# A change to a kernel

A Trainium2 kernel in raw Bass. Each change is traced through the code before it is run; then its result is given, and at the end why.

## The inputs

From the reference program:

~~~python
D_MODEL = 1024
BATCH = 1
SEQ = 1024
DEPTH = 2
N_MIXERS = 4
EPS = 1e-6
D_FF = -(-8 * D_MODEL // (3 * 256)) * 256
GLA_HEADS = 4
GLA_DK = D_MODEL // (2 * GLA_HEADS)
GLA_DV = D_MODEL // GLA_HEADS
GLA_GATE_RANK = 16
GLA_TAU = 16.0
GLA_CHUNK = 64
GLA_IN = 2 * GLA_HEADS * GLA_DK + 2 * GLA_HEADS * GLA_DV + GLA_GATE_RANK
GMLP_D_FFN = 6 * D_MODEL
GMLP_HALF = GMLP_D_FFN // 2
GMLP_GROUPS = 8
GMLP_CHUNK = 128
CONV_WIDTH = 31
NSA_HEADS = 16
NSA_KV_HEADS = 4
NSA_HEAD_DIM = D_MODEL // NSA_HEADS
NSA_CMP_BLOCK = 32
NSA_CMP_STRIDE = 16
NSA_CMP_HIDDEN = 256
NSA_SEL_BLOCK = 64
NSA_TOP_N = 16
NSA_WINDOW = 512
NSA_Q_BLOCK = 128
NSA_IN = NSA_HEADS * NSA_HEAD_DIM + 6 * NSA_KV_HEADS * NSA_HEAD_DIM + 3 * NSA_HEADS
kernel_name = 'hybrid_gla_gmlp_conformer_nsa_trunk'
~~~

The reference program's inputs, by name, type and shape:

~~~text
x: float32 [1, 1024, 1024]
norm_mix: float32 [2, 1024]
norm_ffn: float32 [2, 1024]
norm_final: float32 [1024]
w_ffn_gate: float32 [2, 1024, 2816]
w_ffn_up: float32 [2, 1024, 2816]
w_ffn_down: float32 [2, 2816, 1024]
a_w_in: float32 [1, 1024, 3088]
a_w_gate2: float32 [1, 16, 512]
a_b_gate: float32 [1, 512]
a_g_norm: float32 [1, 256]
a_w_out: float32 [1, 1024, 1024]
b_w_in: float32 [1, 1024, 6144]
b_b_in: float32 [1, 6144]
b_ln_g: float32 [1, 3072]
b_ln_b: float32 [1, 3072]
b_w_s: float32 [1, 8, 128, 128]
b_b_s: float32 [1, 8, 128]
b_w_out: float32 [1, 3072, 1024]
c_w_pw1: float32 [0, 1024, 2048]
c_b_pw1: float32 [0, 2048]
c_w_dw: float32 [0, 31, 1024]
c_b_dw: float32 [0, 1024]
c_ln_g: float32 [0, 1024]
c_ln_b: float32 [0, 1024]
c_w_pw2: float32 [0, 1024, 1024]
c_b_pw2: float32 [0, 1024]
d_w_in: float32 [0, 1024, 2608]
d_pe_k: float32 [0, 32, 64]
d_w_ck1: float32 [0, 2048, 256]
d_w_ck2: float32 [0, 256, 64]
d_pe_v: float32 [0, 32, 64]
d_w_cv1: float32 [0, 2048, 256]
d_w_cv2: float32 [0, 256, 64]
d_w_out: float32 [0, 1024, 1024]
~~~

## The kernel

This version passes the check below. Parts that the changes do not touch are left out, as marked.

~~~python
from contextlib import ExitStack
import numpy as np
import concourse.bass as bass
from concourse import mybir
F32 = mybir.dt.float32
FR = mybir.dt.float32r
U8 = mybir.dt.uint8
ALU = mybir.AluOpType
ACT = mybir.ActivationFunctionType
P = 128
EPS = 1e-6
BANK = 512
# ... lines 13 to 15 left out
LEVELS = [64, 32, 16, 8, 4, 2, 1]
class WeightBlocks:
    def __init__(self, phases):
        self.phase, self.slot, self.landed, self.before = {}, [], [], []
        value, last = [0] * STAGES, [0] * STAGES
# ... lines 21 to 29 left out
    def at(self, name, i, b):
        first, per = self.phase[name]
# ... lines 32 to 38 left out
def trunk_kernel(nc, x, norm_mix, norm_ffn, norm_final, w_ffn_gate, w_ffn_up, w_ffn_down,
# ... lines 40 to 42 left out
    _, S, D = x.shape
    F = w_ffn_gate.shape[2]
    KT = D // P
    TT = S // P
    HALVES = S // BANK
    H = GLA_HEADS
    DK, DV = D // (2 * H), D // H
    RANK = a_w_gate2.shape[1]
    o_k, o_v, o_g, o_a = H * DK, 2 * H * DK, 2 * H * DK + H * DV, 2 * H * DK + 2 * H * DV
    CH = P
    E = b_w_out.shape[1]
    G = b_w_s.shape[1]
    GC = E // G
# ... lines 56 to 60 left out
    x_d = x.rearrange("b (t p) d -> (b t) p d", p=P)
    out_d = out.rearrange("b (t p) d -> (b t) p d", p=P)
# ... lines 63 to 73 left out
    with ExitStack() as top:
        def make(stack, name, shape, dt=F32):
            return stack.enter_context(nc.sbuf_tensor(name, shape, dt))
        def sb(name, shape, dt=F32):
            return make(top, name, shape, dt)
        def sem(name):
            return top.enter_context(nc.semaphore(name))
        ps = top.enter_context(nc.psum_tensor("ps", [P, 8, BANK], F32))
# ... lines 82 to 85 left out
        x_hi = sb("x_hi", [P, KT, S], FR)
        x_lo = sb("x_lo", [P, KT, S], FR)
        ident = sb("ident", [P, P])
        gain_bc = sb("gain_bc", [P, D])
# ... lines 90 to 93 left out
        gla = ExitStack()
        def ga(name, shape, dt=F32):
            return make(gla, name, shape, dt)
# ... lines 97 to 108 stand in the diff
        qk = ga("qk", [P, 2 * H, CH])
        al_c = ga("al_c", [RANK, CH])
        log_a = ga("log_a", [P, H * DK])
        bcum = ga("bcum", [P, H * CH])
        ebuf = ga("ebuf", [P, 2, H * CH])
        zbuf = ga("zbuf", [P, 2, H * CH])
        att = ga("att", [P, H, CH])
# ... lines 116 to 127 stand in the diff
        b_gate = ga("b_gate", [1, H * DK])
        ones = ga("ones", [1, P])
        eb_last = ga("eb_last", [P, H])
        ostat = ga("ostat", [P, 3, H])
        w_hi_more = ga("w_hi_more", [P, 8 * 2 * BANK - RING], FR)
        w_lo_more = ga("w_lo_more", [P, 8 * 2 * BANK - RING], FR)
        gla.close()
        resid = sb("resid", [P, TT, D])
        work = sb("work", [P, 2, D])
# ... lines 137 to 143 left out
        vn = sb("vn", [P, TT, GC])
# ... lines 145 to 151 left out
        st_all = sb("st_all", [P, TT, G, 6])
        mv = sb("mv", [P, TT, 2])
        dev = sb("dev", [P, TT])
        staged = [sem(f"staged_{s}") for s in range(STAGES)]
        w_hi_done, w_lo_done = sem("w_hi_done"), sem("w_lo_done")
# ... lines 157 to 163 stand in the diff
        al_ready, al_copied, al_stored = sem("al_ready"), sem("al_copied"), sem("al_stored")
        proj_ready, qk_copied, v_copied = sem("proj_ready"), sem("qk_copied"), sem("v_copied")
        evac_stored = [sem(f"evac_stored_{s}") for s in range(4)]
        al_ld, xc_ld, qk_ld, v_ld, y_moved = (sem(n) for n in ("al_ld", "xc_ld", "qk_ld", "v_ld", "y_moved"))
        z_ready, g_ready, cum_ready, y_turned, level_ready, k_turned, o_ready, s_ready = (
            sem(n) for n in ("z_ready", "g_ready", "cum_ready", "y_turned", "level_ready", "k_turned",
                             "o_ready", "s_ready"))
        z_abs, z_exp, z_soft, bcum_done, exp_done, q_exp, k_exp, last_exp, g_silu, k_dec_t_done, o_sq, o_root, \
            y_hi_done = (sem(n) for n in (
                "z_abs", "z_exp", "z_soft", "bcum_done", "exp_done", "q_exp", "k_exp", "last_exp", "g_silu",
                "k_dec_t_done", "o_sq", "o_root", "y_hi_done"))
        q_scaled, log_a_done, z_done, level_kept, qk_decayed, state_done, o_inv, y_done, y_lo_done = (
            sem(n) for n in ("q_scaled", "log_a_done", "z_done", "level_kept", "qk_decayed", "state_done",
                             "o_inv", "y_done", "y_lo_done"))
        exponent_done, g_gained = sem("exponent_done"), sem("g_gained")
        xr_ld = [sem(f"xr_ld_{s}") for s in range(2)]
        ao_ready, ao_added = sem("ao_ready"), sem("ao_added")
        f_names = ("gate_ready", "up_ready", "down_ready", "silu_done", "h_hi_done", "prod_done", "h_lo_done",
                   "down_added")
        fsem = [{n: sem(f"{n}_{layer}") for n in f_names} for layer in range(2)]
        bias_ld = [sem(f"bias_ld_{s}") for s in range(2)]
        gv_ready, gv_biased, gv_gelu, gv_stat, gv_kept, mv_done, dev_done, inv_done = (
            sem(n) for n in ("gv_ready", "gv_biased", "gv_gelu", "gv_stat", "gv_kept", "mv_done", "dev_done",
                             "inv_done"))
        gv_stored = [sem(f"gv_stored_{s}") for s in range(4)]
        ws_ld, bu_ld, ln_ld, vn_ld = (sem(n) for n in ("ws_ld", "bu_ld", "ln_ld", "vn_ld"))
        ws_turned, ws_masked = sem("ws_turned"), sem("ws_masked")
        gu_ready, sv_ready, go_ready, gu_gelu, m_hi_done, sv_biased, m_done, m_lo_done, go_added = (
# ... lines 192 to 198 stand in the diff
        def ring(main, more, at, n):
            return main[:, at:at + n] if at < RING else more[:, at - RING:at - RING + n]
# ... lines 201 to 206 left out
        def k4(ap):
            return ap.rearrange("p (k t) -> p k t", k=4)
        def tile(t):
            return slice(t * P, (t + 1) * P)
        def half(h):
            return slice(h * BANK, (h + 1) * BANK)
        def of(i, per, k):
            return i * per + k
# ... lines 215 to 257 left out
        def load_block(sp, name, i, b):
            slot, _, _, before = blocks.at(name, i, b)
            wait(sp, w_lo_done, before)
            for col, n, source in src(name, i, b):
                sp.dma_start(stage[:, slot, col:col + n], source).then_inc(staged[slot], 16)
# ... lines 263 to 266 left out
        def cut_hi(act, name, i, b, used):
            slot, landed, _, _ = blocks.at(name, i, b)
            at, n = place(name, b)
            wait(act, staged[slot], landed)
            if used is not None:
                wait(act, used[0], used[1])
            nc.scalar.activation(w_hi(at, n), stage[:, slot, 0:n], ACT.Copy).then_inc(w_hi_done, 1)
        def cut_lo(pool, name, i, b):
            slot, _, count, _ = blocks.at(name, i, b)
# ... lines 276 to 285 left out
        def norm_square(act, n, t, source, slot):
            nc.scalar.activation(slot, source, ACT.Square,
                                 accum_out=stats[:, n, 0, t:t + 1]).then_inc(squared[n], 1)
            act.wait_ge(squared[n], t + 1)
            nc.scalar.activation(stats[:, n, 1, t:t + 1], stats[:, n, 0, t:t + 1], ACT.Sqrt,
                                 bias=eps_col[:, 0:1], scale=1.0 / D).then_inc(rooted[n], 1)
        def norm_apply(dve, n, t, source, slot):
            dve.wait_ge(rooted[n], t + 1)
            nc.vector.reciprocal(stats[:, n, 2, t:t + 1], stats[:, n, 1, t:t + 1]).then_inc(inverted[n], 1)
            dve.wait_ge(inverted[n], t + 1)
# ... lines 296 to 319 stand in the diff
        q_all, k_all = qk_flat[:, 0:H * CH], qk_flat[:, H * CH:2 * H * CH]
        NL = len(LEVELS)
        NC = S // CH
        vb, vg, v_bias = vn[:, 0:2, :], vn[:, 2:6, :], vn[:, 6:8, :]
        def loop(eng, n, body):
            body(0, False)
            with eng.Fori(1, n - 1) as i:
                body(i, False)
            body(n - 1, True)
# ... lines 329 to 346 stand in the diff
            sp.dma_start(causal[:, :], causal_matrix).then_inc(const_ld, 16)
            sp.dma_start(gnorm_bc[:, :], a_g_norm[0].partition_broadcast(P)).then_inc(const_ld, 16)
            sp.dma_start(w_gate2[:, :], a_w_gate2[0]).then_inc(const_ld, 16)
            sp.dma_start(b_gate[:, :], a_b_gate).then_inc(const_ld, 16)
            def chunk_loads(col, which):
                cols = bass.ds(col, CH)
                if which == "al":
                    sp.dma_start(al_c[:, :], al_d[:, cols]).then_inc(al_ld, 16)
                elif which == "xc":
                    sp.dma_start(f32(xc_hi[:, :, :]), f32(x_hi[:, :, cols])).then_inc(xc_ld, 16)
                    sp.dma_start(f32(xc_lo[:, :, :]), f32(x_lo[:, :, cols])).then_inc(xc_ld, 16)
# ... lines 358 to 361 left out
            for m in range(4):
# ... lines 363 to 365 left out
                if m == 3:
                    sp.wait_ge(turned[0], 2 * TT)
                    sp.wait_ge(x_lo_done[0], 2 * TT)
# ... lines 369 to 371 left out
                for j in range(8):
# ... lines 373 to 379 left out
                    else:
                        sp.wait_ge(v_copied, 8 * (m // 2) + j + 1)
                        dst = v_d[tile(j), half(m // 2)]
                    sp.dma_start(dst, evac[:, q % 4, :]).then_inc(evac_stored[q % 4], 16)
                    if q == 25:
                        for s in range(4):
                            sp.wait_ge(evac_stored[s], 16 * 6)
                        chunk_loads(0, "qk")
            for s in range(4):
                sp.wait_ge(evac_stored[s], 16 * 8)
# ... lines 390 to 394 left out
            def move_y(c, col):
                sp.wait_ge(y_lo_done, of(c, 2, 2))
                cols = bass.ds(col, CH)
                sp.dma_start(f32(x_hi[:, :, cols]), f32(y_hi[:, :, :])).then_inc(y_moved, 16)
                sp.dma_start(f32(x_lo[:, :, cols]), f32(y_lo[:, :, :])).then_inc(y_moved, 16)
            def chunk(c, last):
                before, after = at((c - 1) * CH), at((c + 1) * CH)
                if not isinstance(c, int) or c > 0:
                    move_y(c - 1, before)
                if not last:
# ... lines 405 to 409 left out
                    sp.wait_ge(z_done, of(c, NL, NL))
                    sp.wait_ge(level_ready, of(c, NL + 1, 1))
# ... lines 412 to 414 left out
            def residual(t):
                sp.dma_start(resid[:, t, :], x_d[t]).then_inc(xr_ld[t // 3 > 0], 16)
# ... lines 417 to 425 left out
            sp.wait_ge(g_ready, 2 * NC)
            residual(0)
            residual(1)
            sp.wait_ge(qk_decayed, 2 * NC - 1)
            sp.wait_ge(z_done, NL * NC)
            sp.wait_ge(level_ready, (NL + 1) * (NC - 1) + 1)
# ... lines 432 to 434 left out
            sp.wait_ge(o_ready, 2 * NC)
# ... lines 436 to 442 left out
            sp.wait_ge(normed[0], TT)
            sp.dma_start(gain_bc[:, :], norm_ffn[0].partition_broadcast(P)).then_inc(gain_ld, 16)
# ... lines 445 to 455 left out
            sp.wait_ge(normed[1], TT)
            sp.dma_start(gain_bc[:, :], norm_mix[1].partition_broadcast(P)).then_inc(gain_ld, 16)
# ... lines 458 to 464 left out
            def gv(i, last):
                for par in range(2):
                    for j in range(4):
# ... lines 468 to 473 left out
                        else:
                            load_block(sp, "gp", 0, 2 * j)
                            load_block(sp, "gp", 0, 2 * j + 1)
# ... lines 477 to 480 left out
                    if not last:
                        sp.wait_ge(gv_biased, of(i, 16, 8 * par + 8))
# ... lines 483 to 491 stand in the diff
            def small_loads(g):
                sp.dma_start(ws_raw[:, :], b_w_s[0, bass.ds(g, 1)].rearrange("g t s -> t (g s)")).then_inc(ws_ld, 16)
                sp.dma_start(b_u[:, :], b_b_in[0, bass.ds(g * GC, GC)].rearrange("(e p) -> p e", p=P),
                             allow_slow_non_contiguous=True).then_inc(bu_ld, 16)
                sp.dma_start(bs_bc[:, :], b_b_s[0, bass.ds(g, 1)].rearrange("g t -> (g t)").partition_broadcast(P)
                             ).then_inc(bu_ld, 16)
            def v_loads(g):
                for t in range(TT):
                    sp.dma_start(vn[:, t, :], u_d[bass.ds(g, 1), t, :, :].rearrange("g p c -> p (g c)")
                                 ).then_inc(vn_ld, 16)
                wait(sp, vn_done, of(g, TT, 0))
                cols = bass.ds(g * GC, GC)
# ... lines 504 to 509 stand in the diff
            v_loads(0)
            def gp(g, last):
                for b in range(8, 14):
                    load_block(sp, "gp", g, b)
                if not last:
# ... lines 515 to 518 left out
                    for b in range(8):
                        load_block(sp, "gp", g + 1, b)
                else:
                    for b in range(8):
                        load_block(sp, "ffn1", 0, b)
            loop(sp, G, gp)
            sp.wait_ge(normed[3], TT)
            sp.dma_start(gain_bc[:, :], norm_final.partition_broadcast(P)).then_inc(gain_ld, 16)
# ... lines 527 to 535 stand in the diff
            nc.gpsimd.memset(eps_col[:, :], EPS).then_inc(consts_set, 1)
            for b in range(8):
                cut_lo(pool, "gla", 0, b)
# ... lines 539 to 541 left out
            for b in range(8, 40):
                cut_lo(pool, "gla", 0, b)
            def chunk(c, last):
                pool.wait_ge(bcum_done, c + 1)
                for n, b in enumerate(LEVELS):
                    bv, ev = level(bcum[:, :], b), level(ebuf[:, n % 2, :], b)
                    edge = bv[:, :, 0, b - 1:b].to_broadcast([P, H * CH // (2 * b), b])
                    wait(pool, z_done, of(c, NL, max(n - 1, 0)))
# ... lines 550 to 579 left out
            def gv(i, last):
# ... lines 581 to 608 left out
            loop(pool, G, gp)
            ffn_cuts(1, None)
        @block.scalar
# ... lines 612 to 620 stand in the diff
                if t >= 1:
                    norm_hi(act, 0, t - 1)
            norm_hi(act, 0, TT - 1)
            act.wait_ge(wa_ld, 16)
            nc.scalar.activation(wa_hi[:, :, :], wa_stage[:, :, :], ACT.Copy).then_inc(wa_hi_done, 1)
            def exp_abs(c):
                act.wait_ge(z_ready, c + 1)
                wait(act, log_a_done, of(c, 1, 0))
                nc.scalar.activation(soft[:, :], ps[:, 2, :], ACT.Abs).then_inc(z_abs, 1)
                act.wait_ge(z_abs, c + 1)
                nc.scalar.activation(soft[:, :], soft[:, :], ACT.Exp, scale=-1.0).then_inc(z_exp, 1)
            def softplus(c):
                act.wait_ge(z_exp, c + 1)
                nc.scalar.activation(soft[:, :], soft[:, :], ACT.Ln, bias=1.0).then_inc(z_soft, 1)
            for m in range(4):
                for j in range(8):
# ... lines 637 to 639 left out
                    if m % 2 == 0:
                        q = 8 * m + j
                        act.wait_ge(proj_ready, q + 1)
                        wait(act, evac_stored[q % 4], 16 * (q // 4))
                        nc.scalar.activation(evac[:, q % 4, :], ps[:, 4 + q % 4, :], ACT.Copy).then_inc(qk_copied, 1)
# ... lines 645 to 649 left out
            act.wait_ge(al_ld, 16)
            exp_abs(0)
            softplus(0)
            def turn_hi(c):
                wait(act, y_moved, of(c, 32, 0))
                for b in range(2):
                    act.wait_ge(y_turned, of(c, 2, b + 1))
                    nc.scalar.activation(y_hi[:, 4 * b:4 * b + 4, :], k4(ps[:, 6 + b, :]), ACT.Copy
                                         ).then_inc(y_hi_done, 1)
# ... lines 659 to 664 stand in the diff
                def expo(n):
                    act.wait_ge(exponent_done, of(c, NL, n + 1))
                    nc.scalar.activation(ebuf[:, n % 2, :], ebuf[:, n % 2, :], ACT.Exp).then_inc(exp_done, 1)
                expo(0)
                expo(1)
                if first:
                    for b in range(8):
                        cut_hi(act, "gla", 0, 40 + b, gla_used(3))
# ... lines 673 to 676 left out
                if not last:
                    exp_abs(c + 1)
# ... lines 679 to 687 stand in the diff
                        nc.scalar.activation(k_dec[:, h, :], bcum[:, tile(h)], ACT.Exp, scale=-1.0,
# ... lines 689 to 695 stand in the diff
                    cumulated(c + 1)
                wait(act, y_turned, of(c, 2, 0))
# ... lines 698 to 700 left out
                if not last:
                    act.wait_ge(k_turned, c + 1)
                    wait(act, s_ready, of(c, 2, 0))
                    nc.scalar.activation(k_dec_t[:, :, :], k4(ps[:, 2, :]), ACT.Copy).then_inc(k_dec_t_done, 1)
                    act.wait_ge(log_a_done, c + 2)
                else:
                    for b in range(48, 56):
                        cut_hi(act, "gla", 0, b, gla_used(4))
                for h in range(H):
                    act.wait_ge(o_ready, of(c, 2, h // 2 + 1))
                    nc.scalar.activation(soft[:, 0:DV], ps[:, 6 + h // 2, (h % 2) * DV:(h % 2 + 1) * DV],
                                         ACT.Square, accum_out=ostat[:, 0, h:h + 1]).then_inc(o_sq, 1)
# ... lines 713 to 720 stand in the diff
            for b in range(56, 64):
                cut_hi(act, "gla", 0, b, gla_used(5))
            for t in range(TT + 2):
                if t < TT:
                    act.wait_ge(ao_added, TT + t + 1)
                    wait(act, turned[1], 2 * (t - 1))
                    norm_square(act, 1, t, resid[:, t, :], work[:, t % 2, :])
# ... lines 728 to 732 left out
            def ffn_act(layer, n, after):
                s, name = fsem[layer], f"ffn{layer}"
                before = (go_ready, 16 * G) if layer else gla_used(7)
                def step(i, last):
# ... lines 737 to 751 left out
                    for t in range(TT + (2 if after else 0)):
                        if t < TT:
                            act.wait_ge(s["down_added"], 16 * i + 2 * t + 2)
                            if after:
                                wait(act, turned[n], 2 * (t - 1))
                                if t < 4:
# ... lines 758 to 765 stand in the diff
            ffn_act(0, 2, "gv")
            def gv(i, last):
# ... lines 768 to 787 left out
            def gp(g, last):
# ... lines 789 to 804 left out
                for t in range(TT + 2):
                    if t < TT:
# ... lines 807 to 809 left out
                        if t < 3:
                            cut_hi(act, "ffn1", 0, 2 * t, (gu_ready, 6 * G))
                            cut_hi(act, "ffn1", 0, 2 * t + 1, (gu_ready, 6 * G))
                    if t == TT:
                        cut_hi(act, "ffn1", 0, 6, (go_ready, 16 * G))
                        cut_hi(act, "ffn1", 0, 7, (go_ready, 16 * G))
                    if t >= 2:
                        norm_hi(act, 3, t - 2)
            loop(act, G, gp)
            ffn_act(1, 4, None)
# ... lines 820 to 831 stand in the diff
                nc.vector.scalar_tensor_tensor(out=log_a[:, :], in0=ps[:, 2, :], scalar=0.0, in1=soft[:, :],
                                               op0=ALU.min, op1=ALU.subtract).then_inc(log_a_done, 1)
            def scale_q(c):
                dve.wait_ge(qk_ld, of(c, 16, 16))
                nc.vector.tensor_scalar(q_all, q_all, float(DK) ** -0.5, None, ALU.mult).then_inc(q_scaled, 1)
            for m in (1, 3):
                for j in range(8):
                    q = 8 * m + j
# ... lines 840 to 852 stand in the diff
                    nc.vector.tensor_tensor(y_lo[:, 4 * b:4 * b + 4, :], k4(ps[:, 6 + b, :]),
                                            f32(y_hi[:, 4 * b:4 * b + 4, :]), ALU.subtract).then_inc(y_lo_done, 1)
            def chunk(c, last):
                first = isinstance(c, int) and c == 0
                dve.wait_ge(q_scaled, c + 1)
                def keep(n):
                    dve.wait_ge(level_ready, of(c, NL + 1, n + 1))
                    if n == 0:
                        wait(dve, o_ready, of(c, 2, 0))
                    else:
                        dve.wait_ge(level_kept, of(c, NL + 1, n))
                    nc.vector.tensor_copy(tick[:, :], eps_col[:, :])
                    nc.vector.copy_predicated(att[:, :, :], masks[:, n:n + 1, :].to_broadcast([P, H, CH]),
                                              k4(ps[:, 4 + n % 2, :])).then_inc(level_kept, 1)
                for n, b in enumerate(LEVELS):
                    dve.wait_ge(exp_done, of(c, NL, n + 1))
                    if n >= 2:
                        dve.wait_ge(level_ready, of(c, NL + 1, n))
                    else:
                        wait(dve, level_ready, of(c, NL + 1, 0))
                    ev, zv = level(ebuf[:, n % 2, :], b), level(zbuf[:, n % 2, :], b)
                    nc.vector.tensor_tensor(zv[:, :, 1, :], ev[:, :, 1, :], level(q_all, b)[:, :, 1, :], ALU.mult)
# ... lines 875 to 886 stand in the diff
                        if not last:
                            dve.wait_ge(k_exp, of(c, H, H))
                            nc.vector.tensor_tensor(k_dec[:, :, :], k_dec[:, :, :], qk[:, H:2 * H, :], ALU.mult
                                                    ).then_inc(qk_decayed, 1)
                keep(NL)
                if not last:
                    scale_q(c + 1)
                    dve.wait_ge(last_exp, c + 1)
                    for h in range(H):
# ... lines 896 to 899 left out
                        ).then_inc(state_done, 1)
# ... lines 901 to 910 left out
            for q in range(2 * TT):
# ... lines 912 to 919 left out
                if q == 0:
                    turn_lo(NC - 1)
                if ch and t >= 1:
                    norm_apply(dve, 1, t - 1, resid[:, t - 1, :], work[:, (t - 1) % 2, :])
                if ch and t >= 2:
                    norm_lo(dve, 1, t - 2)
            norm_apply(dve, 1, TT - 1, resid[:, TT - 1, :], work[:, (TT - 1) % 2, :])
# ... lines 927 to 932 stand in the diff
                        dve.wait_ge(ready, of(i, 16, q + 1))
                        nc.vector.tensor_tensor(resid[:, t, half(ch)], resid[:, t, half(ch)], ps[:, 4 + q % 4, :],
                                                ALU.add).then_inc(added, 1)
                    if behind is not None and t >= 4:
# ... lines 937 to 947 stand in the diff
            def ffn_dve(layer, n):
                s = fsem[layer]
# ... lines 950 to 963 left out
            def gv(i, last):
# ... lines 965 to 984 left out
            dve.wait_ge(gv_kept, G)
# ... lines 986 to 997 left out
            def gp(g, last):
# ... lines 999 to 1002 left out
                for q in range(6):
# ... lines 1004 to 1012 left out
                    nc.vector.tensor_tensor(t1, t1, work[:, 0, half(q % 2)], ALU.mult).then_inc(m_done, 1)
# ... lines 1014 to 1022 left out
        def _(pe):
# ... lines 1024 to 1026 left out
            pe.wait_ge(x_lo_done[0], TT)
            def gate_logits(c):
                pe.wait_ge(al_ld, of(c, 16, 16))
                if not isinstance(c, int) or c > 0:
                    pe.wait_ge(state_done, of(c, H, 2 - H))
                pe.matmul(ps[:, 2, :], al_c[:, :], w_gate2[:, :], start=True, stop=False)
                pe.matmul(ps[:, 2, :], ones[:, :], b_gate[:, :], start=False, stop=True).then_inc(z_ready, 1)
            def cumulate(c):
                pe.wait_ge(log_a_done, c + 1)
                for h in range(H):
                    mm = pe.matmul(ps[:, 3, tile(h)], log_a[:, tile(h)], causal[:, :], start=True, stop=True)
                mm.then_inc(cum_ready, 1)
            for m in range(4):
                if m == 1:
                    pe.wait_ge(wa_lo_done, 1)
                    for h in range(HALVES):
                        for k in range(KT):
                            mm = product(pe, ps[0:RANK, 2 * h, :], wa_hi[:, k, :], wa_lo[:, k, :],
                                         x_hi[:, k, half(h)], x_lo[:, k, half(h)], k, k == KT - 1)
                        mm.then_inc(al_ready, 1)
                for j in range(8):
                    q = 8 * m + j
                    if q == 4:
                        pe.wait_ge(x_lo_done[0], 2 * TT)
                    if q == 28:
# ... lines 1052 to 1057 stand in the diff
                        wait(pe, v_copied if m % 2 else qk_copied, 8 * (m // 2) + j - 3)
                    for k in range(KT):
                        if j == 0:
                            block_cut(pe, "gla", 0, 8 * m + k)
                        at = at_gla(m, k)
                        if m % 2 == 0:
                            col = at + (j % H) * P
                            mm = product(pe, ps[:, 4 + q % 4, :], w_hi(col, P), w_lo(col, P),
                                         x_hi[:, k, half(j // H)], x_lo[:, k, half(j // H)], k, k == KT - 1)
                        else:
                            pe_s = (x_hi[:, k, tile(j)], x_lo[:, k, tile(j)])
                            pe.matmul(ps[:, 4 + q % 4, :], pe_s[0], w_hi(at, BANK), start=(k == 0), stop=False)
                            pe.matmul(ps[:, 4 + q % 4, :], pe_s[0], w_lo(at, BANK), start=False, stop=False)
                            mm = pe.matmul(ps[:, 4 + q % 4, :], pe_s[1], w_hi(at, BANK), start=False,
                                           stop=(k == KT - 1))
# ... lines 1073 to 1079 stand in the diff
                for k in range(KT):
                    mm = pe.transpose(ps[:, 6 + k // 4, tile(k % 4)], g_sb[:, tile(k)], ident[:, :])
                    if k % 4 == 3:
                        mm.then_inc(y_turned, 1)
            def chunk(c, last):
                first = isinstance(c, int) and c == 0
                def gate(b, k0, k1):
                    if b == 0:
                        pe.wait_ge(xc_ld, of(c, 32, 32))
                    if k0 == 0:
                        wait(pe, g_silu, of(c, 2, b - 1))
                    for k in range(k0, k1):
                        if first:
                            block_cut(pe, "gla", 0, 8 * (4 + b) + k)
                        at = at_gla(4 + b, k)
                        mm = product(pe, ps[:, b, :], xc_hi[:, k, :], xc_lo[:, k, :], w_hi(at, BANK), w_lo(at, BANK),
                                     k, k == KT - 1)
                    if k1 == KT:
                        mm.then_inc(g_ready, 1)
# ... lines 1099 to 1104 stand in the diff
                        pe.wait_ge(z_done, of(c, NL, n))
                    for h in range(H):
                        z = zbuf[:, (n - 1) % 2, tile(h)]
                        mm = pe.matmul(ps[:, 4 + n % 2, tile(h)], qk[:, H + h, :] if n == 0 else z,
                                       qk[:, h, :] if n == 0 else z, start=True, stop=True)
                    mm.then_inc(level_ready, 1)
                lvl(0)
                gate(0, 0, KT)
                lvl(1)
                if not last:
                    gate_logits(c + 1)
                if not first:
                    turn_y(c - 1)
                lvl(2)
# ... lines 1119 to 1129 stand in the diff
                        mm = pe.transpose(ps[:, 2, tile(h)], k_dec[:, h, :], ident[:, :])
                    mm.then_inc(k_turned, 1)
                if last:
                    pe.wait_ge(qk_decayed, 2 * c + 1)
                wait(pe, y_lo_done, of(c, 2, 0))
                wait(pe, state_done, of(c, H, 2))
                pe.wait_ge(level_kept, of(c, NL + 1, NL + 1))
                pe.wait_ge(v_ld, of(c, 16, 16))
                for h in range(H):
                    o = ps[:, 6 + h // 2, (h % 2) * DV:(h % 2 + 1) * DV]
                    pe.matmul(o, q_dec[:, h, :], state[:, h, :], start=True, stop=False)
                    mm = pe.matmul(o, att[:, h, :], v_sb[:, h * DV:(h + 1) * DV], start=False, stop=True)
                    if h % 2:
                        mm.then_inc(o_ready, 1)
                if not last:
                    pe.wait_ge(k_dec_t_done, c + 1)
                    pe.wait_ge(bcum_done, c + 2)
                    for h in range(H):
                        mm = pe.matmul(ps[:, 3 - h // 2, (h % 2) * DV:(h % 2 + 1) * DV], k_dec_t[:, h, :],
                                       v_sb[:, h * DV:(h + 1) * DV], start=True, stop=True)
                        if h % 2:
                            mm.then_inc(s_ready, 1)
            loop(pe, NC, chunk)
            for q in range(2 * TT):
# ... lines 1154 to 1157 left out
                if q == 2:
                    pe.wait_ge(y_lo_done, 2 * NC)
                for k in range(KT):
                    if t == 0:
                        block_cut(pe, "gla", 0, 48 + 8 * ch + k)
# ... lines 1163 to 1171 stand in the diff
                s, name = fsem[layer], f"ffn{layer}"
                def step(i, last):
                    first = isinstance(i, int) and i == 0
# ... lines 1175 to 1181 stand in the diff
                                wait(pe, s["prod_done"], of(i, 4, p - 1))
                            for k in range(KT):
# ... lines 1184 to 1186 left out
                                mm = product(pe, ps[:, bank, :], w_hi(col, P), w_lo(col, P), x_hi[:, k, half(hf)],
                                             x_lo[:, k, half(hf)], k, k == KT - 1)
                                if first and p == 0 and which == 0 and k == 3:
                                    norm_turn(pe, n_in, TT - 2, work[:, (TT - 2) % 2, :])
                            mm.then_inc(s["up_ready" if which else "gate_ready"], 1)
                            if first and p == 0 and which == 0:
                                norm_turn(pe, n_in, TT - 1, work[:, (TT - 1) % 2, :])
                    for t in range(TT):
                        if t % 4 == 0:
                            pe.wait_ge(s["h_lo_done"], of(i, 4, 2 + t // 2))
                        for ch in range(2):
                            q = 2 * t + ch
                            wait(pe, s["down_added"], of(i, 16, q - 3))
                            for k in range(FT):
# ... lines 1201 to 1203 left out
                                mm = product(pe, ps[:, 4 + q % 4, :], h_hi[:, k, tile(t)], h_lo[:, k, tile(t)],
                                             w_hi(at, BANK), w_lo(at, BANK), k, k == FT - 1)
                            mm.then_inc(s["down_ready"], 1)
# ... lines 1207 to 1210 left out
            def gv(i, last):
                first = isinstance(i, int) and i == 0
                for par in range(2):
                    for t in range(TT):
                        if first and par == 0:
                            pe.wait_ge(x_lo_done[2], 2 * t + 2)
                        wait(pe, gv_biased, of(i, 16, 8 * par + t - 3))
                        for k in range(KT):
# ... lines 1219 to 1221 left out
                            mm = product(pe, ps[:, 4 + t % 4, 0:GC], x_hi[:, k, tile(t)], x_lo[:, k, tile(t)],
                                         w_hi(at, GC), w_lo(at, GC), k, k == KT - 1)
                        mm.then_inc(gv_ready, 1)
# ... lines 1225 to 1227 left out
            def gp(g, last):
                pe.wait_ge(ws_ld, of(g, 16, 16))
                wait(pe, gu_gelu, of(g, 6, 0))
                pe.transpose(ps[:, 1, 0:P], ws_raw[:, :], ident[:, :]).then_inc(ws_turned, 1)
                def spatial(q):
# ... lines 1233 to 1237 left out
                    for c in range(4):
                        mm = pe.matmul(ps[:, 2 + q % 2, tile(c)], vn[:, 4 * hf + c, tile(e)], ws_t[:, :],
                                       start=True, stop=True)
                    mm.then_inc(sv_ready, 1)
                for q in range(6):
# ... lines 1243 to 1246 left out
                    for k in range(KT):
# ... lines 1248 to 1250 left out
                        mm = product(pe, ps[:, q % 2, :], w_hi(col, P), w_lo(col, P), x_hi[:, k, half(hf)],
                                     x_lo[:, k, half(hf)], k, k == KT - 1)
                    mm.then_inc(gu_ready, 1)
# ... lines 1254 to 1256 left out
                for t in range(TT):
                    if t % 4 == 0:
                        pe.wait_ge(m_lo_done, of(g, 6, 3 + 3 * (t // 4)))
                    for ch in range(2):
                        q = 2 * t + ch
                        wait(pe, go_added, of(g, 16, q - 3))
                        for k in range(GE):
# ... lines 1264 to 1266 left out
                            mm = product(pe, ps[:, 4 + q % 4, :], m_hi[:, k, tile(t)], m_lo[:, k, tile(t)],
                                         w_hi(at, BANK), w_lo(at, BANK), k, k == GE - 1)
                        mm.then_inc(go_ready, 1)
# ... lines 1270 to 1297 left out
~~~

## The check

Each version is built for the chip and then run in the instruction-level simulator with its race detector on. The run must end, and the outputs must be finite and agree with the reference within bounds. A version can fail by a data race, a semaphore race, a deadlock, NaN or inf, wrong values, a read of memory that it has not written, or a refusal by the build. The simulator fills memory that was never written with NaN and refuses most reads of bytes that still belong to an earlier tile.

## Change 1, to the kernel above

~~~diff
--- before.py
+++ after.py
@@ -97,12 +97,13 @@
         early = ExitStack()
         x_in = make(early, "x_in", [P, 2, D])
         xn0 = make(early, "xn0", [P, 2, D])
-        evac = make(early, "evac", [P, 4, BANK])
+        x_more = make(early, "x_more", [P, 2, D])
         mask_stage = make(early, "mask_stage", [P, len(LEVELS) + 1, CH])
         al_sb = make(early, "al_sb", [RANK, S])
         wa_stage = make(early, "wa_stage", [P, KT, RANK])
         wa_hi = make(early, "wa_hi", [P, KT, RANK], FR)
         wa_lo = make(early, "wa_lo", [P, KT, RANK], FR)
+        evac = make(early, "evac", [P, 4, BANK])
         early.close()
         xc_hi = ga("xc_hi", [P, KT, CH], FR)
         xc_lo = ga("xc_lo", [P, KT, CH], FR)
@@ -116,12 +117,12 @@
         q_dec = ga("q_dec", [P, H, CH])
         k_dec = ga("k_dec", [P, H, CH])
         k_dec_t = ga("k_dec_t", [P, H, CH])
-        soft = ga("soft", [P, H * DK])
         v_sb = ga("v_sb", [P, D])
-        state = ga("state", [P, H, DV])
         y_hi = ga("y_hi", [P, KT, CH], FR)
         y_lo = ga("y_lo", [P, KT, CH], FR)
         g_sb = ga("g_sb", [P, D])
+        soft = ga("soft", [P, H * DK])
+        state = ga("state", [P, H, DV])
         masks = ga("masks", [P, len(LEVELS) + 1, CH], U8)
         gnorm_bc = ga("gnorm_bc", [P, DV])
         w_gate2 = ga("w_gate2", [RANK, H * DK])
@@ -157,7 +158,7 @@
         const_ld, wa_ld, wa_hi_done, wa_lo_done, consts_set = (
             sem(n) for n in ("const_ld", "wa_ld", "wa_hi_done", "wa_lo_done", "consts_set"))
         gain_ld, masks_made = sem("gain_ld"), sem("masks_made")
-        x_ld = [sem(f"x_ld_{s}") for s in range(2)]
+        x_ld = [sem(f"x_ld_{s}") for s in range(4)]
         squared, rooted, inverted, normed, turned, x_hi_done, x_lo_done = (
             [sem(f"{n}_{i}") for i in range(5)]
             for n in ("squared", "rooted", "inverted", "normed", "turned", "x_hi_done", "x_lo_done"))
@@ -192,7 +193,7 @@
             sem(n) for n in ("gu_ready", "sv_ready", "go_ready", "gu_gelu", "m_hi_done", "sv_biased", "m_done",
                              "m_lo_done", "go_added"))
         vn_centred, vn_scaled, vn_done = sem("vn_centred"), sem("vn_scaled"), sem("vn_done")
-        out_stored = [sem(f"out_stored_{s}") for s in range(2)]
+        out_stored = [sem(f"out_stored_{s}") for s in range(5)]
         def wait(eng, s, value):
             if not isinstance(value, int) or value > 0:
                 eng.wait_ge(s, value)
@@ -296,24 +297,32 @@
             dve.wait_ge(gain_ld, 16 * (n + 1))
             nc.vector.scalar_tensor_tensor(out=slot, in0=source, scalar=stats[:, n, 2, t:t + 1], in1=gain_bc[:, :],
                                            op0=ALU.mult, op1=ALU.mult).then_inc(normed[n], 1)
+        def turn_bank(t, b):
+            return 2 * b + (0 if t in (0, 2, 4) else 1)
         def norm_turn(pe, n, t, slot):
             pe.wait_ge(normed[n], t + 1)
-            wait(pe, x_lo_done[n], 2 * t)
+            wait(pe, x_lo_done[n], 2 * (t - 1 if t < 6 else t))
             for k in range(KT):
-                mm = pe.transpose(ps[:, 1 + 2 * (k // 4), tile(k % 4)], slot[:, tile(k)], ident[:, :])
+                mm = pe.transpose(ps[:, turn_bank(t, k // 4), tile(k % 4)], slot[:, tile(k)], ident[:, :])
                 if k % 4 == 3:
                     mm.then_inc(turned[n], 1)
         def norm_hi(act, n, t):
             for b in range(2):
                 act.wait_ge(turned[n], 2 * t + b + 1)
-                nc.scalar.activation(x_hi[:, 4 * b:4 * b + 4, tile(t)], k4(ps[:, 1 + 2 * b, :]),
+                nc.scalar.activation(x_hi[:, 4 * b:4 * b + 4, tile(t)], k4(ps[:, turn_bank(t, b), :]),
                                      ACT.Copy).then_inc(x_hi_done[n], 1)
         def norm_lo(dve, n, t):
             for b in range(2):
                 dve.wait_ge(x_hi_done[n], 2 * t + b + 1)
-                nc.vector.tensor_tensor(x_lo[:, 4 * b:4 * b + 4, tile(t)], k4(ps[:, 1 + 2 * b, :]),
+                nc.vector.tensor_tensor(x_lo[:, 4 * b:4 * b + 4, tile(t)], k4(ps[:, turn_bank(t, b), :]),
                                         f32(x_hi[:, 4 * b:4 * b + 4, tile(t)]),
                                         ALU.subtract).then_inc(x_lo_done[n], 1)
+        def x_slot(t):
+            return (x_in if t % 4 < 2 else x_more)[:, t % 2, :]
+        vn_flat = vn[:, :, :].rearrange("p t c -> p (t c)")
+        def out_slot(t):
+            s = t % 5
+            return work[:, s, :] if s < 2 else vn_flat[:, (s - 2) * D:(s - 1) * D]
         def level(ap, b):
             return ap.rearrange("p (m two b) -> p m two b", two=2, b=b)
         qk_flat = qk[:, :, :].rearrange("p h t -> p (h t)")
@@ -329,18 +338,24 @@
         block = top.enter_context(nc.Block())
         @block.sync
         def _(sp):
-            sp.dma_start(x_in[:, 0, :], x_d[0]).then_inc(x_ld[0], 16)
+            def load_x(t):
+                wait(sp, normed[0], t - 3)
+                sp.dma_start(x_slot(t), x_d[t]).then_inc(x_ld[t % 4], 16)
+            load_x(0)
             sp.dma_start(gain_bc[:, :], norm_mix[0].partition_broadcast(P)).then_inc(gain_ld, 16)
-            sp.dma_start(x_in[:, 1, :], x_d[1]).then_inc(x_ld[1], 16)
+            load_x(1)
             sp.dma_start(ident[:, :], identity).then_inc(const_ld, 16)
-            for b in range(4):
+            load_block(sp, "gla", 0, 0)
+            load_x(2)
+            load_block(sp, "gla", 0, 1)
+            load_x(3)
+            for b in range(2, 6):
                 load_block(sp, "gla", 0, b)
-            for t in range(2, TT):
-                sp.wait_ge(normed[0], t - 1)
-                sp.dma_start(x_in[:, t % 2, :], x_d[t]).then_inc(x_ld[t % 2], 16)
-                if t < 4:
-                    load_block(sp, "gla", 0, 2 * t)
-                    load_block(sp, "gla", 0, 2 * t + 1)
+            load_x(4)
+            load_block(sp, "gla", 0, 6)
+            load_block(sp, "gla", 0, 7)
+            for t in range(5, TT):
+                load_x(t)
             sp.dma_start(wa_stage[:, :, :], a_w_in[0, :, o_a:o_a + RANK].rearrange("(k p) r -> p k r", p=P)
                          ).then_inc(wa_ld, 16)
             sp.dma_start(mask_stage[:, :, :], level_masks).then_inc(const_ld, 16)
@@ -483,9 +498,6 @@
                         sp.dma_start(v_bias[:, par, :],
                                      b_b_in[0, bass.ds((i + 1) * (2 * GC) + (E + par * GC), GC)].partition_broadcast(P)
                                      ).then_inc(bias_ld[par], 16)
-            loop(sp, G // 2, gv)
-            sp.wait_ge(normed[2], TT)
-            sp.dma_start(gain_bc[:, :], norm_ffn[1].partition_broadcast(P)).then_inc(gain_ld, 16)
             def group_loads(g):
                 small_loads(g)
                 v_loads(g)
@@ -504,6 +516,9 @@
                 sp.dma_start(ln_g_bc[:, :], b_ln_g[0, cols].partition_broadcast(P)).then_inc(ln_ld, 16)
                 sp.dma_start(ln_b_bc[:, :], b_ln_b[0, cols].partition_broadcast(P)).then_inc(ln_ld, 16)
             small_loads(0)
+            loop(sp, G // 2, gv)
+            sp.wait_ge(normed[2], TT)
+            sp.dma_start(gain_bc[:, :], norm_ffn[1].partition_broadcast(P)).then_inc(gain_ld, 16)
             for s in range(4):
                 sp.wait_ge(gv_stored[s], 16 * G * TT // 4)
             sp.wait_ge(mv_done, TT)
@@ -527,9 +542,9 @@
             ffn_loads(1)
             for t in range(TT):
                 sp.wait_ge(normed[4], t + 1)
-                sp.dma_start(out_d[t], work[:, t % 2, :]).then_inc(out_stored[t % 2], 16)
-            for s in range(2):
-                sp.wait_ge(out_stored[s], 16 * TT // 2)
+                sp.dma_start(out_d[t], out_slot(t)).then_inc(out_stored[t % 5], 16)
+            for s in range(5):
+                sp.wait_ge(out_stored[s], 16 * ((TT - 1 - s) // 5 + 1))
         @block.gpsimd
         def _(pool):
             nc.gpsimd.memset(ones[:, :], 1.0).then_inc(consts_set, 1)
@@ -612,9 +627,9 @@
         def _(act):
             act.wait_ge(consts_set, 2)
             for t in range(TT):
-                act.wait_ge(x_ld[t % 2], 16 * (t // 2 + 1))
+                act.wait_ge(x_ld[t % 4], 16 * (t // 4 + 1))
                 wait(act, turned[0], 2 * (t - 1))
-                norm_square(act, 0, t, x_in[:, t % 2, :], xn0[:, t % 2, :])
+                norm_square(act, 0, t, x_slot(t), xn0[:, t % 2, :])
                 if t < 4:
                     cut_hi(act, "gla", 0, 2 * t, None)
                     cut_hi(act, "gla", 0, 2 * t + 1, None)
@@ -659,6 +674,7 @@
             def cumulated(c):
                 act.wait_ge(cum_ready, c + 1)
                 wait(act, exponent_done, of(c, NL, 0))
+                wait(act, last_exp, of(c, 1, 0))
                 nc.scalar.activation(bcum[:, :], ps[:, 3, :], ACT.Copy, scale=1.0 / GLA_TAU).then_inc(bcum_done, 1)
             def chunk(c, last):
                 first = isinstance(c, int) and c == 0
@@ -679,9 +695,10 @@
                 expo(2)
                 if not first:
                     turn_hi(c - 1)
+                expo(3)
                 if not last:
                     softplus(c + 1)
-                expo(3)
+                expo(4)
                 if not last:
                     wait(act, k_turned, of(c, 1, 0))
                     for h in range(H):
@@ -689,7 +706,6 @@
                                              bias=bcum[:, h * CH + CH - 1:h * CH + CH]).then_inc(k_exp, 1)
                     wait(act, state_done, of(c, H, 2))
                     nc.scalar.activation(eb_last[:, :], bcum[:, CH - 1::CH], ACT.Exp).then_inc(last_exp, 1)
-                expo(4)
                 expo(5)
                 expo(6)
                 if not last:
@@ -713,8 +729,6 @@
                     act.wait_ge(o_sq, of(c, H, h + 1))
                 nc.scalar.activation(ostat[:, 1, :], ostat[:, 0, :], ACT.Sqrt, bias=eps_col[:, 0:1],
                                      scale=1.0 / DV).then_inc(o_root, 1)
-            for s in range(4):
-                act.wait_ge(evac_stored[s], 16 * 8)
             cumulated(0)
             loop(act, NC, chunk)
             turn_hi(NC - 1)
@@ -758,8 +772,8 @@
                                     cut_hi(act, after, 0, 2 * t, (s["up_ready"], of(i, 4, 4)))
                                     cut_hi(act, after, 0, 2 * t + 1, (s["up_ready"], of(i, 4, 4)))
                             else:
-                                wait(act, out_stored[t % 2], 16 * (t // 2))
-                            norm_square(act, n, t, resid[:, t, :], work[:, t % 2, :])
+                                wait(act, out_stored[t % 5], 16 * (t // 5))
+                            norm_square(act, n, t, resid[:, t, :], work[:, t % 2, :] if after else out_slot(t))
                         if after and t >= 2:
                             norm_hi(act, n, t - 2)
                 loop(act, FSTEPS, step)
@@ -820,12 +834,15 @@
         @block.vector
         def _(dve):
             for t in range(TT):
-                norm_apply(dve, 0, t, x_in[:, t % 2, :], xn0[:, t % 2, :])
+                norm_apply(dve, 0, t, x_slot(t), xn0[:, t % 2, :])
                 if t >= 1:
                     norm_lo(dve, 0, t - 1)
             norm_lo(dve, 0, TT - 1)
             dve.wait_ge(const_ld, 16 * 6)
             nc.vector.tensor_copy(masks[:, :, :], mask_stage[:, :, :]).then_inc(masks_made, 1)
+            dve.wait_ge(masks_made, 1)
+            nc.vector.memset(state[:, :, :], 0.0).then_inc(state_done, 1)
+            nc.vector.memset(att[:, :, :], 0.0).then_inc(state_done, 1)
             def log_sigmoid(c):
                 dve.wait_ge(z_soft, c + 1)
                 wait(dve, cum_ready, of(c, 1, 0))
@@ -840,13 +857,12 @@
                     dve.wait_ge(proj_ready, q + 1)
                     dve.wait_ge(evac_stored[q % 4], 16 * (q // 4))
                     nc.vector.tensor_copy(evac[:, q % 4, :], ps[:, 4 + q % 4, :]).then_inc(v_copied, 1)
+                    if m == 3 and j == 4:
+                        dve.wait_ge(al_ld, 16)
+                        log_sigmoid(0)
                     if m == 3 and j == 6:
-                        log_sigmoid(0)
-            dve.wait_ge(masks_made, 1)
-            nc.vector.memset(state[:, :, :], 0.0).then_inc(state_done, 1)
-            nc.vector.memset(att[:, :, :], 0.0).then_inc(state_done, 1)
+                        scale_q(0)
             dve.wait_ge(state_done, 2)
-            scale_q(0)
             def turn_lo(c):
                 for b in range(2):
                     dve.wait_ge(y_hi_done, of(c, 2, b + 1))
@@ -875,12 +891,11 @@
                     nc.vector.tensor_tensor(zv[:, :, 0, :], ev[:, :, 0, :], level(k_all, b)[:, :, 0, :],
                                             ALU.mult).then_inc(z_done, 1)
                     keep(n)
-                    if n == 2:
-                        if not first:
-                            turn_lo(c - 1)
-                        if not last:
-                            log_sigmoid(c + 1)
-                    if n == 4:
+                    if n == 2 and not first:
+                        turn_lo(c - 1)
+                    if n == 3 and not last:
+                        log_sigmoid(c + 1)
+                    if n == 5:
                         dve.wait_ge(q_exp, c + 1)
                         nc.vector.tensor_tensor(q_dec[:, :, :], q_dec[:, :, :], qk[:, 0:H, :], ALU.mult
                                                 ).then_inc(qk_decayed, 1)
@@ -927,6 +942,8 @@
             norm_lo(dve, 1, TT - 2)
             norm_lo(dve, 1, TT - 1)
             def add_down(i, ready, added, n, turned_too, behind=None):
+                def normalised(t):
+                    return work[:, t % 2, :] if turned_too else out_slot(t)
                 for t in range(TT):
                     for ch in range(2):
                         q = 2 * t + ch
@@ -937,11 +954,11 @@
                         behind(t)
                     if n is not None:
                         if t >= 1:
-                            norm_apply(dve, n, t - 1, resid[:, t - 1, :], work[:, (t - 1) % 2, :])
+                            norm_apply(dve, n, t - 1, resid[:, t - 1, :], normalised(t - 1))
                         if t >= 2 and turned_too:
                             norm_lo(dve, n, t - 2)
                 if n is not None:
-                    norm_apply(dve, n, TT - 1, resid[:, TT - 1, :], work[:, (TT - 1) % 2, :])
+                    norm_apply(dve, n, TT - 1, resid[:, TT - 1, :], normalised(TT - 1))
                     if turned_too:
                         norm_lo(dve, n, TT - 2)
                         norm_lo(dve, n, TT - 1)
@@ -1052,6 +1069,8 @@
                         pe.wait_ge(const_ld, 16 * 6)
                         pe.wait_ge(consts_set, 2)
                         gate_logits(0)
+                    if q == 31:
+                        cumulate(0)
                     if j < 4 and m:
                         wait(pe, qk_copied if m % 2 else v_copied, 8 * ((m - 1) // 2) + j + 5)
                     elif j >= 4:
@@ -1073,7 +1092,6 @@
                     mm.then_inc(proj_ready, 1)
                     if q < 4:
                         norm_turn(pe, 0, 4 + q, xn0[:, q % 2, :])
-            cumulate(0)
             pe.wait_ge(state_done, 2)
             def turn_y(c):
                 pe.wait_ge(y_done, c + 1)
@@ -1099,6 +1117,8 @@
                 def lvl(n):
                     if not first or n >= 2:
                         pe.wait_ge(level_kept, of(c, NL + 1, n - 1))
+                    else:
+                        pe.wait_ge(v_copied, 13 if n == 0 else 16)
                     if n == 0:
                         pe.wait_ge(q_scaled, c + 1)
                     else:
@@ -1119,11 +1139,14 @@
                 gate(1, 0, KT // 2)
                 lvl(3)
                 lvl(4)
-                gate(1, KT // 2, KT)
+                gate(1, KT // 2, 6)
                 if not last:
                     cumulate(c + 1)
-                for n in range(5, NL + 1):
-                    lvl(n)
+                lvl(5)
+                gate(1, 6, 7)
+                lvl(6)
+                gate(1, 7, KT)
+                lvl(7)
                 if not last:
                     pe.wait_ge(qk_decayed, of(c, 2, 2))
                     for h in range(H):
@@ -1163,9 +1186,9 @@
                     at = at_gla(6 + ch, k)
                     mm = product(pe, ps[:, 4 + q % 4, :], x_hi[:, k, tile(t)], x_lo[:, k, tile(t)], w_hi(at, BANK),
                                  w_lo(at, BANK), k, k == KT - 1)
+                    if q == 1 and k == 3:
+                        turn_y(NC - 1)
                 mm.then_inc(ao_ready, 1)
-                if q == 0:
-                    turn_y(NC - 1)
                 if ch and t >= 2:
                     norm_turn(pe, 1, t - 2, work[:, (t - 2) % 2, :])
             def ffn_pe(layer, n_in, n):
@@ -1175,7 +1198,7 @@
                     for p in range(4):
                         hf, j = p // 2, p % 2
                         if first:
-                            pe.wait_ge(x_lo_done[n_in], TT if p == 0 else 2 * TT)
+                            pe.wait_ge(x_lo_done[n_in], TT + 2 if p == 0 else 2 * TT)
                         wait(pe, s["silu_done"], of(i, 4, p - 1))
                         for which, bank in ((0, p % 2), (1, 2 + p % 2)):
                             if which:
~~~

### Trace

1. The hunks, in order.
 - `early`: `x_more` added, `evac` moved to the end.
 - GLA: `soft` and `state` moved behind `g_sb`.
 - `x_ld` goes 2→4, `out_stored` 2→5.
 - `turn_bank` spreads the norm transposes over banks 0–3, with a looser `x_lo_done` wait. `x_slot`, `vn_flat` and `out_slot` are new.
 - SP: new x/weight load order, `small_loads(0)` before the gv loop, five output slots.
 - ACT: four x semaphores, a `last_exp` wait in `cumulated`, `softplus` and `expo(4)` moved, the `evac_stored` waits removed, output slots.
 - DVE: memsets, `log_sigmoid` and `scale_q` moved, `q_dec` at n == 5, `normalised`.
 - PE: `cumulate(0)` at q == 31, `v_copied` waits in `lvl`, gate 1 split, `turn_y(NC-1)` inside q == 1, `TT + 2`.

2. Addresses from the GLA base, per partition.
 - Early: x_in 0–8192, xn0 –16384, x_more –24576, mask_stage –28672, al_sb –32768, wa_stage –33280, wa_hi –33792, wa_lo –34304, evac –42496.
 - Later tiles: xc_hi/xc_lo 0–8192, qk –12288, al_c –12800, log_a –14848, bcum –16896, ebuf –20992, zbuf –25088, att –27136, q_dec –29184, k_dec –31232, k_dec_t –33280, v_sb –37376, y_hi –41472, y_lo –45568, g_sb –49664, soft –51712, state –55808.
 - The early set ends below the GLA set, so the peak does not grow.

3. Does an early write hit a live early tile?
 - `soft` and `state` start above 42496, so `exp_abs(0)` and the state memset touch no early bytes.
 - `att` overlaps mask_stage. Its memset follows `dve.wait_ge(masks_made, 1)`, after the copy has read it.
 - `log_a` lies in xn0, whose transposes ended before `x_lo_done[0]` reached 16.
 - `bcum` and `ebuf` reach x_more. They follow `cum_ready` or `bcum_done`, which follow `log_a_done`, behind DVE's last read of x.

4. ACT lost its `evac_stored` waits. Does `y_hi`, now over evac, overwrite a tile being stored? `turn_hi(0)` waits for `y_turned`, and `turn_y` for `y_done`. That output needs `o_ready`, and PE waits for `v_ld` first. SP waits for all four `evac_stored` at 128 before it can reload the complete `v_d`. `v_sb` follows the same wait. The chain replaces the removed wait.

5. The x ring: `wait(sp, normed[0], t - 3)`. For t = 4 the value is 1, so tile 0 has left x_in slot 0. For t = 7 it is 4, so tile 3 has left x_more slot 1. ACT waits for `x_ld[t % 4]` at 16, then 32 from t = 4. Blocks 0–5 before `load_x(4)` need at most cuts that ACT makes beside tiles 0–3, all already loaded. No cycle appears.

6. Transpose banks: tiles 0, 2, 4 use 0 and 2; tiles 1, 3, 5, 6, 7 use 1 and 3.
 - Tile 4 waits for 6, so tile 2 has been read.
 - Tile 5 waits for 8, covering tile 3.
 - Tile 6 waits for 12 and tile 7 for 14, covering 5 and 6.
 - No bank is rewritten while ACT or DVE reads it, which the Trainium skill says would raise a collision.

7. Can FFN gate bank 0 collide with tile 4? The wait is now `TT + 2` = 10, so tiles 0–4 are out of banks 0 and 2. Tile 6 is transposed at k == 3 into banks 1 and 3 while the gate accumulates in 0. Up uses bank 2, and p = 1 (banks 1, 3) waits for 16. In the tails of ffn0 and the last gp, `normed` comes after DVE's products, which follow the silu or gelu reads of banks 0 and 1, and after DVE's own reads of banks 2 and 3.

8. The moved memsets mean `state_done` 2 no longer covers the v evacuation. `lvl(0)` writes bank 4: `v_copied` 13 covers q = 28. `lvl(1)` writes bank 5: 16 covers everything, including banks 6 and 7 for later turns and outputs.

9. Does `log_sigmoid(0)` at q = 28 close a cycle?
 - PE issues `gate_logits(0)` before q = 28. ACT runs `softplus(0)` after its m loop. DVE then makes `log_a`, and `cumulate(0)` at q == 31 consumes it.
 - PE's q = 31 needs `v_copied` 12, which is q = 27.
 - ACT's m = 3 cuts and SP's loads beside them are left out. The printed `gla_used(3)` for blocks 40–47 suggests that 32–39 need only m = 2. An SP load placed behind a v store of j ≥ 5 would matter, but no printed line puts one there.
 - `scale_q(0)` at q = 30 needs the qk load issued at q == 25, already past its waits. No cycle is shown.

10. Chunk order, c = 0, then middle.
 - `expo(4)` needs exponent 5, whose pool wait is z_done 4, produced before `log_sigmoid(c + 1)` at n == 3. `softplus(c+1)` follows `expo(3)`, so DVE gets `z_soft`.
 - `cumulate(c+1)` sits after `lvl(4)`, and log_sigmoid needs only level 3.
 - At n == 5, `k_exp` precedes `expo(5)` on ACT.
 - `cumulated(c+1)` waits for `last_exp` c + 1, so bcum's last reader on ACT is done.
 - The last trip skips these.

11. Gate 1 runs k 0–3, 4–5, 6, 7 in bank 1, with levels in 4/5 and the cumulation in 3 between. The Trainium skill says a first matmul clears only its own bank's bits, so the partial sum survives. Only the last piece increments `g_ready`. SP's g_ready users gain delay only.

12. `turn_y(NC-1)` inside q == 1 writes banks 6 and 7 while bank 5 accumulates. q == 2 uses 6 after `y_lo_done` 2·NC. DVE's `turn_lo` follows q == 0, which PE has already finished.

13. Output slots: vn holds 8·384 = 3072 floats, exactly three rows of 1024. Tiles 0–4 use slots 0–4, and tiles 5–7 wait for `out_stored` 16 on slots 0–2. Final waits are 32, 32, 32, 16, 16. The last gp's reads of vn precede its `go` results, on which the last norm rests.

14. `small_loads(0)` fills `ws_raw`, `b_u` and `bs_bc`, separately named from vn's `v_bias`. It follows SP's wait for `normed[1]`, after GLA. Their allocation is left out. Counts stay 16 and 32.

15. The riskiest new access is the norm transpose in banks 0 and 2 beside the FFN gate, closed by `TT + 2`. Next is the earlier `log_sigmoid(0)`, whose neighbours are partly unprinted. No fault follows from the printed lines, so the forecast is a pass.

Verdict before the run: it passes the check (chance of passing: 82 in 100).

### Result

The version passed the check.

## Why change 1 passed

A near version failed with a data race:

~~~text
PsumBankConflict: PSUM bank conflict (core 0): PE WRITE(ps) and the earlier Activation READ(ps) both use PSUM bank 0, partitions 0-31, and nothing orders them: the earlier instruction is Activation instruction #356 and engine PE is only synchronized with Activation instructions through #353.
Prior Instruction I-2957 : ACT Activation wait:S[turned_1]>=9 out=[dt.float32r@x_hi_set+512:[[8192, 128], [1024, 4], [1, 128]]] in=[dt.float32@ps_set:[[4096, 128], [1, 512]], 0, 1, 0] func=ActivationFunctionType.Copy  update:S[x_hi_done_1]++1
[cut]
~~~

From that version to this one:

~~~diff
--- before.py
+++ after.py
@@ -1199,5 +1199,5 @@
                         hf, j = p // 2, p % 2
                         if first:
-                            pe.wait_ge(x_lo_done[n_in], TT if p == 0 else 2 * TT)
+                            pe.wait_ge(x_lo_done[n_in], TT + 2 if p == 0 else 2 * TT)
                         wait(pe, s["silu_done"], of(i, 4, p - 1))
                         for which, bank in ((0, p % 2), (1, 2 + p % 2)):
~~~

The place most easily broken is the start of the FFN step on PE. `turn_bank` now puts tiles 0, 2 and 4 of the norm transposes into banks 0 and 2, while the first gate product (p == 0) accumulates in bank 0.

Tile 5 is turned before that product. Its looser `norm_turn` wait, `2 * (t - 1 if t < 6 else t)`, gives 8 and covers only tiles 0–3. `norm_turn` of tile 6, which waits for 12, comes after the k == 3 product, too late for the first gate matmul. Only the line `TT + 2 if p == 0 else 2 * TT` stands between them: 10 means that both halves of tile 4 have passed `norm_lo`, hence also `norm_hi`.

The near version waits for `TT` = 8 there. Its message names the pair: a PE write and an Activation read in bank 0. The read waits for `turned_1` >= 9 = 2·4 + 0 + 1 and writes `x_hi` at +512 = 4·128, so it is tile 4's first half.

The rule comes from the message: two engines in one bank and quadrant must be ordered. The Trainium skill's PSUM page says the same of the hardware. The near version on a chip: not run.

The trace in hindsight. The forecast was right. Steps 6 and 7 decided it: step 7's "so tiles 0–4 are out of banks 0 and 2" is the fact that the near version lacks.

Step 10 is false in one number: "whose pool wait is z_done 4". For n = 4 the printed `max(n - 1, 0)` gives 3 in chunk 0. DVE makes that still earlier, so its conclusion stands.

Steps 5, 7, 9 and 14 rested partly on left-out lines: the stage count, the FFN bodies, the loads and cuts of m = 3, and the allocation of the small buffers. The pass settles those doubts for the simulator's run only.

To carry over. When transposes are spread over more PSUM banks and their mutual waits are loosened, check the next phase's first matmul in each newly used bank against the last tile read from it, and count whether its wait covers that tile.
